# A change to a kernel

A Trainium2 kernel in raw Bass. Each change is traced through the code before it is run; then its result is given, and at the end why.

## The inputs

From the reference program:

~~~python
D_MODEL = 2048
BATCH = 1
SEQ = 256
DEPTH = 2
A_WIDTH = D_MODEL // 2
B_WIDTH = D_MODEL - A_WIDTH
A_GROUPS = 8
A_GROUP_DIM = A_WIDTH // A_GROUPS
CHUNK = 128
CONV_WIDTH = 3
ATTN_HEAD_DIM = 128
ATTN_HEADS = D_MODEL // ATTN_HEAD_DIM
DILATED_BRANCHES = ((128, 1), (512, 4), (2048, 16))
ATTN_BLOCK = 128
ROPE_THETA = 10000.0
FFN_DIM = 4 * D_MODEL
N_EVEN = (DEPTH + 1) // 2
N_ODD = DEPTH // 2
RMS_EPS = 1e-6
LN_EPS = 1e-5
ROPE_DIM = 64
Q_BLOCK = 128
NORM_EPS = 1e-6
NEG_INF = -1e30
DA_HEADS = 4
DA_QK_DIM = 64
DA_V_DIM = 128
DA_WIDTH = DA_HEADS * DA_V_DIM
DA_SUBLN_EPS = 1e-5
SW_HEADS = 16
SW_KV_HEADS = 2
SW_HEAD_DIM = 64
SW_WINDOW = 128
SW_WIDTH = SW_HEADS * SW_HEAD_DIM
SW_KV_WIDTH = SW_KV_HEADS * SW_HEAD_DIM
MLA_HEADS = 4
MLA_NOPE_DIM = 128
MLA_ROPE_DIM = 64
MLA_V_DIM = 128
MLA_Q_RANK = 512
MLA_KV_RANK = 512
MLA_WIDTH = MLA_HEADS * MLA_V_DIM
D_MIX = DA_WIDTH + SW_WIDTH + MLA_WIDTH
D_IN = 5952
_drawn_inputs = setup_inputs
def setup_inputs(seed=0):
    out = dict(first_inputs(seed))
    for name, value in second_inputs(seed + 1).items():
        if name != "x":
            out[name + "_2"] = value
    return out
def setup_inputs(seed=0):
    import zlib
    import numpy as np
    out = dict(_drawn_inputs(seed))
    spreads = {}
    factors = {'pre_norm_w_2': 3.189,
     'post_norm_w_2': 4.845,
     'diff_lambda_q1_2': 3.382,
     'diff_lambda_k1_2': 3.653,
     'diff_lambda_q2_2': 8.0,
     'diff_lambda_k2_2': 4.761,
     'diff_subln_w_2': 8.0,
     'sink_logits_2': 7.836,
     'mla_q_norm_w_2': 8.0,
     'mla_kv_norm_w_2': 8.0}
    for name, (base, spread) in spreads.items():
        noise = np.random.default_rng([zlib.crc32(name.encode()), seed]).standard_normal(out[name].shape)
        drawn = base * np.exp(spread * noise) if base else spread * noise
        out[name] = jnp.asarray(drawn.astype(out[name].dtype))
    for name, factor in factors.items():
        out[name] = (out[name] * factor).astype(out[name].dtype)
    return out
~~~

## The kernel

This version passes the check below. Parts that the changes do not touch are left out, as marked.

~~~python
import math
import numpy as np
import concourse.bass as bass
from concourse import mybir
from contextlib import ExitStack
F32 = mybir.dt.float32
F32R = mybir.dt.float32r
I32 = mybir.dt.int32
ACT = mybir.ActivationFunctionType
ALU = mybir.AluOpType
AXIS_X = mybir.AxisListType.X
P = 128
TOKENS = 256
TB = TOKENS // P
D = 2048
KB = D // P
UNITS = 16
LAYERS = 2
A_BLOCKS = 8
HEADS = 16
FFN_QUARTERS = 4
DA_HEADS, SW_BLOCKS, MLA_HEADS = 4, 8, 4
N_MIX0 = 5 * A_BLOCKS
N_OUT = KB
N_MLP = FFN_QUARTERS * 2 * KB
N_QKV = 3 * HEADS
N_DA = 4 * DA_HEADS
N_KV = 4
N_SW = 2 * SW_BLOCKS
N_LATENT = 8
N_MLA = 2 * MLA_HEADS
N_LAYER2 = N_DA + N_KV + N_SW + N_LATENT + N_MLA + N_OUT
C_MIX0 = 0
C_OUT0 = C_MIX0 + N_MIX0
C_MLP0 = C_OUT0 + N_OUT
C_QKV = C_MLP0 + N_MLP
C_OUT1 = C_QKV + N_QKV
C_MLP1 = C_OUT1 + N_OUT
C_LAYER2 = C_MLP1 + N_MLP
CHUNKS = C_LAYER2 + LAYERS * N_LAYER2
SECTIONS = (C_MLP0, C_QKV, C_MLP1, C_LAYER2, C_LAYER2 + N_LAYER2)
AHEAD = 3
LOADED = CHUNKS + AHEAD
NORM_EPS = 1e-6
LN_EPS = 1e-5
# ... lines 46 to 51 stand in the diff
COLS = 3 * P
NORMS = 6
G_PRE = 0
G_POST = G_PRE + NORMS * KB
CONV = G_POST + NORMS * KB
Q_NORM = CONV + 3 * A_BLOCKS
KV_NORM = Q_NORM + LAYERS * LATENT
SUBLN = KV_NORM + LAYERS * LATENT
SINK = SUBLN + LAYERS
INV_FREQ = SINK + LAYERS * 16
SIGN = INV_FREQ + 1
LAM_INIT = SIGN + 1
N_COLS = LAM_INIT + 2 * LAYERS
def squares_pre(n):
    return 2 * KB * n
def squares_post(n):
    return 2 * KB * n + KB
def build(nc, stream, x_t, columns, lambdas, w_spatial, b_spatial, positions, tables, out):
    ctx = ExitStack()
    with ctx:
        def sb(name, shape, dt=F32):
            return ctx.enter_context(nc.sbuf_tensor(name, shape, dt))
        sems = {}
        def sem(name):
            if name not in sems:
                sems[name] = ctx.enter_context(nc.semaphore(name))
            return sems[name]
        with nc.sbuf_tensor("raw", [P, 4, UNITS * P], F32) as raw:
# ... lines 80 to 83 left out
        with nc.sbuf_tensor("x_squares", [P, KB, TOKENS], F32) as x_squares:
            pass
        inner = sb("inner", [P, KB, 2, TOKENS], F32R)
        h = sb("h", [P, KB, TOKENS])
        with nc.sbuf_tensor("branch", [P, KB, TOKENS], F32) as branch:
            pass
        with nc.sbuf_tensor("latent", [P, 2 * LATENT, 2, TOKENS], F32R) as latent:
            pass
        sb("branch_or_latent", [P, KB, TOKENS])
        a_v = branch[:, 0:8, :].rearrange("p a b -> p (a b)").rearrange("p (n f) -> p n f", n=TB)
        spatial = branch[:, 8:12, :].rearrange("p a b -> p (a b)").rearrange("p (g t) -> p g t", g=A_BLOCKS)
        bias_s = branch[:, 12:16, :].rearrange("p a b -> p (a b)").rearrange("p (g t) -> p g t", g=A_BLOCKS)
        col = sb("col", [P, N_COLS])
        consts = sb("consts", [P, 2 * P + 3 * COLS + 2 * TOKENS])
        ident = consts[:, 0:P]
        ones = consts[:, P:2 * P]
        mask_dil = consts[:, 2 * P:2 * P + COLS]
        mask_causal = consts[:, 2 * P + COLS:2 * P + 2 * COLS]
        mask_window = consts[:, 2 * P + 2 * COLS:2 * P + 3 * COLS]
        rope1 = consts[:, 2 * P + 3 * COLS:].rearrange("p (a t) -> p a t", a=2)
        rope_q = rope1
        rope2 = sb("rope2", [P, 2, TOKENS])
        rope_s = sb("rope_s", [P, 2, TOKENS])
        y = sb("y", [P, 2, TOKENS])
        scaled = sb("scaled", [P, 2, TOKENS])
        source = sb("source", [P, 2, TOKENS])
        sq = sb("sq", [P, 2, TOKENS])
# ... lines 111 to 116 stand in the diff
        swapped = sb("swapped", [P, TOKENS])
        turned = sb("turned", [P, TOKENS])
        q_t = sb("q_t", [P, TOKENS])
        k_t = sb("k_t", [P, TOKENS])
        v_t = sb("v_t", [P, TOKENS])
        v_nat = sb("v_nat", [P, TB, P])
        kw_t = sb("kw_t", [P, TOKENS])
        vw_nat = sb("vw_nat", [P, TB, P])
        kr_t = sb("kr_t", [P, TOKENS])
        qr_t = kw_t
        gate = sb("gate", [P, TOKENS])
        tanh_g = sb("tanh_g", [P, TOKENS])
        normed = source[:, 1, :]
        prob = sb("prob", [P, 2, COLS])
        prob_t = sb("prob_t", [P, 2, COLS])
        conv_in = prob[:, 0, 0:TOKENS + 2]
        bn = prob[:, 1, 0:TB * 12].rearrange("p (n k f) -> p n k f", n=TB, k=2)
        lam_vectors = prob_t[:, :, 0:256]
        small = sb("small", [P, 74])
        minus_half = sb("minus_half", [P, TB])
        def neg_max(bank, t=None):
            return small[:, 2 * bank:2 * bank + 2] if t is None else small[:, 2 * bank + t:2 * bank + t + 1]
        def denom(bank, t=None):
            return small[:, 4 + 2 * bank:6 + 2 * bank] if t is None else small[:, 4 + 2 * bank + t:5 + 2 * bank + t]
        def inverse(bank, t=None):
            return small[:, 8 + 2 * bank:10 + 2 * bank] if t is None else small[:, 8 + 2 * bank + t:9 + 2 * bank + t]
# ... lines 143 to 151 left out
        score = [psum_bank(f"score{i}") for i in range(2)]
        head_out = psum_bank("head_out")
        extra = psum_bank("extra")
# ... lines 155 to 173 left out
        def _(sp):
# ... lines 175 to 194 left out
            for m, c in enumerate(SECTIONS):
# ... lines 196 to 213 left out
            for part in range(4):
                b = part * KB // 4
                sp.wait_ge(sem("h_ready"), KB * (NORMS - 1) + b + KB // 4)
# ... lines 217 to 219 left out
        def _(pe):
# ... lines 221 to 251 left out
            def product_last(c, s, x, m):
# ... lines 253 to 264 left out
                pe.wait_ge(sem("square_added"), squares_post(m) + KB - 1)
                column_sums(sum_sq[:, :], True, False)
# ... lines 267 to 287 left out
            def product_early(c, split0, late, order=None, hooks=None):
                order = order or list(range(KB))
                early = KB - late
                first_of[0] = order[0]
                for s in range(3):
                    pe.wait_ge(high_ready, c + s + 1)
                    pe.wait_ge(summed, c + s - 3)
                    for i, kt in enumerate(order[:early]):
# ... lines 296 to 298 left out
                            pe.wait_ge(sem("inner_ready"), split0 + i + 1)
                        high_unit(s, kt, inner)
                for s in range(3):
                    pe.wait_ge(low_ready, c + s + 1)
                    for kt in order[:early]:
                        low_unit(s, kt, inner, False)
                    for i, kt in enumerate(order[early:]):
                        if s == 0:
                            pe.wait_ge(sem("inner_ready"), split0 + early + i + 1)
                        high_unit(s, kt, inner)
                    for kt in order[early:]:
                        mm = low_unit(s, kt, inner, kt == order[-1])
                    mm.then_inc(product_done, 1)
            def column_sums(part, first, last):
                for n in range(TB):
                    mm = nc.tensor.matmul(extra[:, TOKENS + n:TOKENS + n + 1], part[:, n * P:(n + 1) * P],
                                          ones[:, 0:1], start=(first and n == 0), stop=last, skip_group_check=True)
                return mm
            def sum_over_features(part, done):
                column_sums(part, True, True).then_inc(sem(done), 1)
            def spread(r):
                pe.wait_ge(sem("root_ready"), r + 1)
                for n in range(TB):
                    mm = nc.tensor.matmul(extra[:, n * P:(n + 1) * P], root_of[:, n:n + 1].to_broadcast([P, P]), ident,
                                          start=True, stop=True, skip_group_check=True)
                mm.then_inc(sem("spread_done"), 1)
# ... lines 325 to 331 stand in the diff
                spread(r)
            def scores(u, bank, pairs, q_ready):
                q_ready()
                pe.wait_ge(sem("prob_t_ready"), at(u - 1))
                for (lo, hi, t0) in ((0, P, 0), (P, COLS, P)):
                    for i, (q, k) in enumerate(pairs):
                        mm = nc.tensor.matmul(score[bank][:, lo:hi], q[:, t0:t0 + P], k[:, 0:hi - lo],
                                              start=(i == 0), stop=(i == len(pairs) - 1))
                mm.then_inc(sem("scores_done"), 1)
            def turn_prob(u, bank, count=1):
                pe.wait_ge(sem("prob_ready"), u + count)
                for lo, to in ((0, 0), (P, P), (2 * P, 2 * P)):
                    mm = nc.tensor.transpose(score[bank][:, to:to + P], prob[:, bank, lo:lo + P], ident)
                mm.then_inc(sem("prob_turned"), count)
            def turn_value(v, o):
                pe.wait_ge(sem("v_scaled"), v + 1)
                pe.wait_ge(sem("out_read"), at(o))
                for n in range(TB):
                    mm = nc.tensor.transpose(head_out[:, TOKENS + n * P:TOKENS + (n + 1) * P],
                                             v_t[:, n * P:(n + 1) * P], ident)
                mm.then_inc(sem("v_turned"), 1)
            def weigh(u, bank, values, o, v=None, part=(0, P), count=1, last=True):
                pe.wait_ge(sem("prob_t_ready"), u + count)
                if v is not None:
                    pe.wait_ge(sem("v_ready"), v + 1)
                pe.wait_ge(sem("out_read"), at(o))
# ... lines 358 to 368 left out
            def out_section(c0, split0, late, m, order=None, hooks=None):
                product_early(c0, split0, late, order, hooks)
# ... lines 371 to 375 left out
            def mlp_section(c0, split0, n, r, m):
                def quarter(q, first, last):
# ... lines 378 to 387 left out
                    with pe.Fori(1, KB // 4 - int(last)) as i:
                        for s in range(4):
                            product(c + 4 * i + s, s, inner)
                    if last:
# ... lines 392 to 407 left out
            def stat_of_input():
                pe.wait_ge(sem("tables_landed"), 16)
                pe.wait_ge(sem("square_added"), KB)
                column_sums(sum_sq[:, :], True, False)
                column_sums(turned[:, :], False, True).then_inc(sem("stat_done"), 1)
# ... lines 413 to 486 left out
            for l in range(LAYERS):
# ... lines 488 to 496 left out
                def diff_stat(hd):
                    pe.wait_ge(sem("head_squared"), DA_HEADS * l + hd + 1)
                    pe.wait_ge(sem("scale_ready"), 5 + 7 * l + hd)
                    sum_over_features(head_sq, "stat_done")
# ... lines 501 to 561 left out
                def latent_stat(i):
                    pe.wait_ge(sem("latent_squared"), 2 * LATENT * l + i + 1)
                    pe.wait_ge(sem("scale_ready"), 9 + 7 * l + i // LATENT)
                    for n in range(TB):
                        mm = nc.tensor.matmul(extra[:, TOKENS + n:TOKENS + n + 1], latent_sq[:, i % 2, n * P:(n + 1) * P],
# ... lines 567 to 615 left out
                    if hd > 1:
                        hooks[9] = lambda: mla_weigh(hd - 2)
                    product(c + 2 * hd, (2 * hd) % 4, xs, hooks=hooks)
                    if hd == 0:
                        spread(r0 + 6)
                    latent_products(c + 2 * hd + 1, (2 * hd + 1) % 4, hd)
                    if hd:
                        mla_turns(hd - 1)
                hd = MLA_HEADS - 1
                out_section(c + N_MLA, 160 + KB * l, 2, 4 + l, hooks={
                    9: lambda: mla_weigh(hd - 1), 14: lambda: mla_scores(hd), 34: lambda: mla_turns(hd),
                    41: lambda: mla_weigh(hd)})
            stat_post(NORMS - 1, 23)
        @block.scalar
        def _(act):
            def high(c, s, units=UNITS):
                act.wait_ge(landed[s], (c - s) * 4 + 16)
                nc.scalar.activation(w_high[:, s, 0:units * P], raw[:, s, 0:units * P], ACT.Copy)\
                    .then_inc(high_ready, 1)
            def ahead(c, s, units=UNITS):
                high(c + AHEAD, (s + AHEAD) % 4, units)
            def square(src, k, s, ready):
                ready()
                act.wait_ge(sem("square_added"), at(k - 1))
                nc.scalar.activation(sq[:, s % 2, :], src, ACT.Square).then_inc(sem("squared"), 1)
            def input_high(n, b):
                nc.scalar.activation(xs[:, b, 0, :], h[:, b, :], ACT.Copy,
                                     scale=column(G_PRE + KB * n + b)).then_inc(sem("xs_high"), 1)
            def norm_input(n, c):
# ... lines 645 to 651 stand in the diff
                nc.scalar.activation(dyn(branch, b), dyn(branch, b), ACT.Copy, scale=column(G_POST + KB * m + b))\
                    .then_inc(sem("gained"), 1)
            def out_section(c0, m, more=True):
                def one(i, s):
                    c = c0 + 4 * i + s
                    if more or not isinstance(i, int) or not s:
                        ahead(c, s)
                    square(dyn(branch, 4 * i + s), squares_post(m) + 4 * i + s, s,
                           lambda: act.wait_ge(summed, c + 1))
                    gain(m, 4 * i + s)
                def last(b, s):
                    if more:
                        ahead(c0 + b, s)
                    square(acc[s][:, 0:TOKENS], squares_post(m) + b, s,
                           lambda: act.wait_ge(product_done, c0 + b + 1))
                    nc.scalar.activation(branch[:, b, :], acc[s][:, 0:TOKENS], ACT.Copy,
                                         scale=column(G_POST + KB * m + b)).then_inc(sem("gained"), 1)
                with act.Fori(0, KB // 4 - 1) as i:
                    for s in range(4):
                        one(i, s)
                for s in range(3):
                    one(KB // 4 - 1, s)
                last(KB - 1, 3)
            def split_high(src, b, s):
                act.wait_ge(sem("source_ready"), src + 1)
                nc.scalar.activation(dyn2(inner, b, 0), source[:, s, :], ACT.Copy).then_inc(sem("inner_high"), 1)
            def mlp_section(c0, src0, m, after_first=None):
                def quarter(q, first, last):
# ... lines 680 to 690 left out
                    def one(i, s):
# ... lines 692 to 694 left out
                        if last:
                            square(dyn(branch, b), squares_post(m) + b, s,
# ... lines 697 to 700 left out
                    with act.Fori(0, KB // 4 - int(last)) as i:
                        for s in range(4):
                            one(i, s)
                    if last:
                        for s in range(3):
                            one(KB // 4 - 1, s)
                        square(branch[:, KB - 1, :], squares_post(m) + KB - 1, 3,
# ... lines 708 to 715 left out
            def swap(rot, c, s, half, to=swapped, free=None):
# ... lines 717 to 719 left out
            def exchange(src, half, to=swapped):
                for a in range(0, P, half):
                    b = a + half if (a // half) % 2 == 0 else a - half
                    cp = nc.scalar.activation(to[a:a + half, :], src[b:b + half, :], ACT.Copy)
                cp.then_inc(sem("swapped_ready"), 1)
            def exp_scores(u, bank, sink=None):
                act.wait_ge(sem("negmax_ready"), u + 1)
                for t, (lo, hi) in enumerate(((0, P), (P, COLS))):
# ... lines 728 to 732 left out
            def copy_prob(u, bank, count=1):
                act.wait_ge(sem("prob_turned"), u + count)
                nc.scalar.activation(prob_t[:, bank, :], score[bank][:, 0:COLS], ACT.Copy)\
                    .then_inc(sem("prob_t_ready"), count)
            def copy_value(v, to):
                act.wait_ge(sem("v_turned"), v + 1)
                nc.scalar.activation(to[:, :, :], head_out[:, TOKENS:].rearrange("p (n f) -> p n f", n=TB), ACT.Copy)\
                    .then_inc(sem("v_ready"), 1)
            act.wait_ge(sem("half_set"), 1)
            nc.scalar.activation(sq[:, 0, 0:TB], minus_half[:, :], ACT.Copy)
            act.wait_ge(sem("columns_landed"), 16)
            half = UNITS * P // 2
            for b in range(KB):
# ... lines 746 to 748 left out
                if b == 3:
                    act.wait_ge(sem("first_landed"), 16)
                    nc.scalar.activation(w_high[:, 0, 0:half], raw[:, 0, 0:half], ACT.Copy).then_inc(sem("first_high"), 1)
                if b == 7:
                    act.wait_ge(landed[0], 16)
                    nc.scalar.activation(w_high[:, 0, half:], raw[:, 0, half:], ACT.Copy).then_inc(high_ready, 1)
            high(1, 1)
            high(2, 2)
            for part in range(2):
                k = part * KB // 2
                nc.scalar.activation(x_squares[:, k:k + KB // 2, :], h[:, k:k + KB // 2, :], ACT.Square)\
                    .then_inc(sem("squared"), KB // 2)
            def copy_av(j):
                act.wait_ge(sem("av_turned"), j + 1)
                nc.scalar.activation(a_v[:, :, j * P:(j + 1) * P],
                                     head_out[:, 0:TOKENS].rearrange("p (n f) -> p n f", n=TB), ACT.Copy)\
                    .then_inc(sem("av_copied"), 1)
            def gelu_av(j):
                act.wait_ge(sem("av_scaled"), j + 1)
                act.wait_ge(sem("av_turned"), at(j - 1))
                nc.scalar.activation((q_t, k_t)[j % 2][:, :], scaled[:, j % 2, :], ACT.Gelu_apprx_tanh)\
# ... lines 770 to 778 left out
            def gating(j, first):
                c = A_BLOCKS + 4 * j
                for s in range(4):
                    if first and s == 0:
                        copy_av(A_BLOCKS - 1)
                    if s == 3:
                        act.wait_ge(sem("au_scaled"), j + 1)
                        act.wait_ge(sem("source_ready"), at(2 * j))
                        nc.scalar.activation(k_t[:, :], scaled[:, 1, :], ACT.Gelu_apprx_tanh)\
# ... lines 788 to 806 left out
            def head_high(hd):
                act.wait_ge(sem("head_done"), hd + 1)
                nc.scalar.activation(dyn2(inner, hd, 0), head_out[:, 0:TOKENS], ACT.Copy)\
# ... lines 810 to 839 left out
            for l in range(LAYERS):
# ... lines 841 to 843 left out
                def gate_tanh(g):
                    act.wait_ge(sem("gate_scaled"), gate0 + g + 1)
                    nc.scalar.activation(tanh_g[:, :], scaled[:, 1, :], ACT.Tanh, scale=0.5)\
                        .then_inc(sem("tanh_ready"), 1)
                def diff_square(hd):
                    act.wait_ge(sem("head_done"), done0 + hd + 1)
                    nc.scalar.activation(head_sq[:, :], head_out[:, 0:TOKENS], ACT.Square)\
# ... lines 851 to 909 left out
                for i in range(N_LATENT):
# ... lines 911 to 914 left out
                    nc.scalar.activation(latent[:, i, 0, :], scaled[:, i % 2, :], ACT.Copy,
                                         scale=latent_gain(l, i)).then_inc(sem("latent_high"), 1)
                    if i > 1:
                        act.wait_ge(sem("latent_counted"), N_LATENT * l + i - 1)
                    nc.scalar.activation(latent_sq[:, i % 2, :], scaled[:, i % 2, :], ACT.Square)\
                        .then_inc(sem("latent_squared"), 1)
                    if i == 1:
                        split_high(src0 + 11, 11, 0)
                c = c + N_LATENT
                for hd in range(MLA_HEADS):
                    s = (2 * hd) % 4
                    if hd > 1:
                        split_high(src0 + 10 + hd, 10 + hd, 0)
                    if hd:
                        exp_scores(u0 + 23 + hd, (hd - 1) % 2)
                    ahead(c + 2 * hd, s)
                    gate_tanh(12 + hd)
                    act.wait_ge(product_done, c + 2 * hd + 2)
                    act.wait_ge(sem("rot_sin"), rot0 + 18 + hd)
                    exchange(acc[(s + 3) % 4][:, TOKENS:], 32)
                    if hd:
                        copy_value(v0 + 4 + hd, v_nat)
                        copy_prob(u0 + 23 + hd, (hd - 1) % 2)
                    ahead(c + 2 * hd + 1, s + 1)
                split_high(src0 + 14, 14, 0)
                exp_scores(u0 + 27, 1)
                copy_value(v0 + 8, v_nat)
                copy_prob(u0 + 27, 1)
                split_high(src0 + 15, 15, 0)
                out_section(c + N_MLA, 4 + l, l < LAYERS - 1)
        @block.gpsimd
        def _(pool):
            def add_squares(k0, stats=None, count=KB):
                pool.wait_ge(sem("squared"), k0 + 2)
                pool.wait_ge(sem("square_added"), k0)
                if stats is not None:
                    pool.wait_ge(sem("stat_done"), stats)
                nc.gpsimd.tensor_tensor(sum_sq[:, :], sq[:, 0, :], sq[:, 1, :], ALU.add)\
                    .then_inc(sem("square_added"), 2)
                for b in range(2, count):
                    pool.wait_ge(sem("squared"), k0 + b + 1)
# ... lines 956 to 961 stand in the diff
                nc.gpsimd.tensor_tensor(root_of, mean_of, minus_half[:, :], ALU.pow).then_inc(sem("root_ready"), 1)
            nc.gpsimd.memset(minus_half[:, :], -0.5).then_inc(sem("half_set"), 1)
            nc.gpsimd.memset(conv_in[:, 0:2], 0.0).then_inc(sem("pad_set"), 1)
            pool.wait_ge(sem("half_set"), 1)
            root(0)
            pool.wait_ge(sem("spatial_landed"), 16)
            nc.gpsimd.affine_select(out=spatial, in_=spatial, compare_op=ALU.is_ge, fill=0.0, base=0,
                                    pattern=[[0, A_BLOCKS], [1, P]], channel_multiplier=-1)\
                .then_inc(sem("spatial_ready"), 1)
            pool.wait_ge(sem("av_var_ready"), 1)
            nc.gpsimd.tensor_tensor(av_root, av_var, minus_half[:, :], ALU.pow).then_inc(sem("av_root_ready"), 1)
# ... lines 973 to 988 stand in the diff
            def low(c, s, units=UNITS):
                dve.wait_ge(high_ready, c + 1)
                V.tensor_tensor(w_low[:, s, 0:units * P], raw[:, s, 0:units * P], w_high[:, s, 0:units * P],
                                ALU.subtract).then_inc(low_ready, 1)
            def ahead(c, s, units=UNITS):
                low(c + AHEAD, (s + AHEAD) % 4, units)
            def sum_halves(c, s, to=None):
                dve.wait_ge(product_done, c + 1)
                V.tensor_reduce(y[:, s % 2, :] if to is None else to, acc[s][:, :].rearrange("p (a t) -> p t a", a=2),
                                AXIS_X, ALU.add)\
                    .then_inc(summed, 1)
            def scale_by(to, c, s, scale, done):
                dve.wait_ge(summed, c + 1)
                V.tensor_tensor(to, y[:, s % 2, :], scale, ALU.mult).then_inc(sem(done), 1)
            def mean(r, count, eps, stat_sem, value):
                dve.wait_ge(sem(stat_sem), value)
                dve.wait_ge(sem("root_ready"), at(r))
                V.tensor_scalar(mean_of, extra[:, TOKENS:TOKENS + TB], 1.0 / count, eps, ALU.mult, ALU.add)\
                    .then_inc(sem("mean_ready"), 1)
            def scale_out(r, copied, to):
                dve.wait_ge(sem("spread_done"), r + 1)
                V.tensor_copy(to, extra[:, 0:TOKENS]).then_inc(sem("scale_ready"), 1)
                dve.wait_ge(sem("scale_ready"), copied + 1)
            def xs_low(n, b):
                dve.wait_ge(sem("xs_high"), KB * n + b + 1)
                V.scalar_tensor_tensor(out=xs[:, b, 1, :], in0=h[:, b, :], scalar=column(G_PRE + KB * n + b),
                                       in1=xs[:, b, 0, :], op0=ALU.mult, op1=ALU.subtract)\
                    .then_inc(sem("xs_ready"), 1)
            def norm(m, n, r, c):
# ... lines 1018 to 1034 stand in the diff
                if c is not None:
                    dve.wait_ge(summed, c - 1)
                    V.tensor_copy(unused, acc[3][:, 0:TB]).then_inc(summed, 1)
                for i in late:
                    xs_low(n, i)
                if c is not None:
                    low(c + 3, 3)
            def norm_scale(r, sd, copied, c=None):
                mean(r, D, NORM_EPS, "stat_done", sd + 1)
                if c is not None:
                    for s in range(2):
                        sum_halves(c + s, s)
                scale_out(r, copied, scale_pre[:, :])
            def first_rotations(c, rot, cos, table):
                V.tensor_tensor(scaled[:, 0, :], y[:, 0, :], table[:, 0, :], ALU.mult).then_inc(sem("rot_cos"), 1)
                V.tensor_tensor(scaled[:, 1, :], y[:, 1, :], table[:, 0, :], ALU.mult).then_inc(sem("rot_cos"), 1)
                for i, (halves, to) in enumerate(((swapped, q_t), (tanh_g, k_t))):
                    dve.wait_ge(sem("swapped_ready"), rot + i + 1)
                    dve.wait_ge(sem("rotated"), rot + i)
                    V.tensor_tensor(turned[:, :], halves[:, :], table[:, 1, :], ALU.mult).then_inc(sem("rot_sin"), 1)
                    dve.wait_ge(sem("rot_sin"), rot + i + 1)
                    dve.wait_ge(sem("rot_cos"), cos + i + 1)
                    V.tensor_tensor(to[:, :], scaled[:, i, :], turned[:, :], ALU.add).then_inc(sem("rotated"), 1)
            def split_low(split, b, s):
                dve.wait_ge(sem("inner_high"), split + 1)
                V.tensor_tensor(dyn2(inner, b, 1), source[:, s, :], dyn2(inner, b, 0), ALU.subtract)\
                    .then_inc(sem("inner_ready"), 1)
            def out_section(c0, more=True):
                def one(i, s):
                    c = c0 + 4 * i + s
                    sum_halves(c, s, dyn(branch, 4 * i + s))
# ... lines 1066 to 1074 left out
            def mlp_section(c0, split0, up0):
                def quarter(q, first, last):
                    def up_four(i, first_four):
                        for s in range(4):
# ... lines 1079 to 1082 left out
                            scale_by(scaled[:, s % 2, :], c, s, scale_pre[:, :], "up_scaled")
                            dve.wait_ge(sem("up_scaled"), up + 1)
                            V.scalar_tensor_tensor(out=source[:, s % 2, :], in0=scaled[:, s % 2, :], scalar=0.0,
                                                   in1=scaled[:, s % 2, :], op0=ALU.max, op1=ALU.mult)\
# ... lines 1087 to 1094 left out
                    def one(i, s):
                        b = 4 * i + s
                        c = c0 + 2 * KB * q + KB + b
                        if first:
                            sum_halves(c, s, dyn(branch, b))
                        else:
                            sum_halves(c, s)
                            dve.wait_ge(summed, c + 1)
                            V.tensor_tensor(dyn(branch, b), dyn(branch, b), y[:, s % 2, :], ALU.add)\
                                .then_inc(sem("down_added"), 1)
                        ahead(c, s)
                    with dve.Fori(0, KB // 4 - int(last)) as i:
                        for s in range(4):
                            one(i, s)
                    if last:
# ... lines 1110 to 1114 left out
                        V.tensor_tensor(branch[:, KB - 1, :], branch[:, KB - 1, :], acc[3][:, 0:TOKENS], ALU.add)\
# ... lines 1116 to 1120 left out
            def rotate_cos(c, s, table):
                dve.wait_ge(summed, c + 1)
                V.tensor_tensor(scaled[:, 0, :], y[:, s % 2, :], table[:, 0, :], ALU.mult).then_inc(sem("rot_cos"), 1)
            def rotate(rot, cos, table, to, free):
                dve.wait_ge(sem("swapped_ready"), rot + 1)
                V.tensor_tensor(turned[:, :], swapped[:, :], table[:, 1, :], ALU.mult).then_inc(sem("rot_sin"), 1)
# ... lines 1127 to 1129 left out
                V.tensor_tensor(to[:, :], scaled[:, 0, :], turned[:, :], ALU.add).then_inc(sem("rotated"), 1)
            def mask_max(u, bank, mask, scale, neg_sink=None):
                dve.wait_ge(sem("scores_done"), u + 1)
                dve.wait_ge(sem("prob_turned"), at(u - 1))
                V.scalar_tensor_tensor(out=prob[:, bank, :], in0=score[bank][:, 0:COLS], scalar=scale, in1=mask,
                                       op0=ALU.mult, op1=ALU.add).then_inc(sem("masked"), 1)
                dve.wait_ge(sem("masked"), u + 1)
                for t, (lo, hi) in enumerate(((0, P), (P, COLS))):
# ... lines 1138 to 1143 left out
            def normalise(u, bank, sink=None):
                dve.wait_ge(sem("exp_ready"), 2 * u + 2)
                if sink is not None:
                    dve.wait_ge(sem("sink_ready"), sink + 1)
                    V.tensor_tensor(denom(bank), denom(bank), exp_sink(bank), ALU.add).then_inc(sem("sink_added"), 1)
# ... lines 1149 to 1151 left out
                for t, (lo, hi) in enumerate(((0, P), (P, COLS))):
                    op = V.tensor_scalar(prob[:, bank, lo:hi], prob[:, bank, lo:hi], inverse(bank, t), None, ALU.mult)
# ... lines 1154 to 1156 left out
            for b in range(KB):
                xs_low(0, b)
# ... lines 1159 to 1168 left out
            for part, to in enumerate((sum_sq, turned)):
                k = part * KB // 2
                dve.wait_ge(sem("squared"), k + KB // 2)
                V.tensor_reduce(to[:, :], x_squares[:, k:k + KB // 2, :].rearrange("p k t -> p t k"), AXIS_X, ALU.add)\
                    .then_inc(sem("square_added"), KB // 2)
            def scale_av(j):
                dve.wait_ge(sem("av_gelu"), at(j - 1))
                scale_by(scaled[:, j % 2, :], j, j, scale_pre[:, :], "av_scaled")
# ... lines 1177 to 1187 left out
            def gating(j, first):
# ... lines 1189 to 1192 left out
                if first:
# ... lines 1194 to 1201 left out
                    V.tensor_scalar(av_var, av_moments[:, 1:4:2], LN_EPS, None, ALU.add).then_inc(sem("av_var_ready"), 1)
# ... lines 1203 to 1206 left out
                scale_by(scaled[:, 1, :], c + 1, 1, scale_pre[:, :], "bx_scaled")
                dve.wait_ge(sem("bx_scaled"), j + 1)
                dve.wait_ge(sem("gc_ready"), j + 1)
                V.tensor_tensor(conv_in[:, 2:], scaled[:, 1, :], v_t[:, :], ALU.mult).then_inc(sem("conv_in_ready"), 1)
                dve.wait_ge(sem("conv_in_ready"), j + 1)
                V.tensor_scalar(q_t[:, :], conv_in[:, 0:TOKENS], column(CONV + j), None, ALU.mult)\
                    .then_inc(sem("tap"), 1)
                for tap in (1, 2):
                    dve.wait_ge(sem("tap"), 3 * j + tap)
                    V.scalar_tensor_tensor(out=q_t[:, :], in0=conv_in[:, tap:tap + TOKENS],
                                           scalar=column(CONV + A_BLOCKS * tap + j), in1=q_t[:, :],
                                           op0=ALU.mult, op1=ALU.add).then_inc(sem("tap"), 1)
                ahead(c + 1, 1)
                dve.wait_ge(sem("mix_done"), at(j))
                for n in range(TB):
                    src = a_v[:, n, :].rearrange("p (j f) -> p j f", f=P)
                    op = V.tensor_scalar(v_nat[:, n, :], dyn(src, j), av_moments[:, 2 * n:2 * n + 1],
                                         av_root[:, n:n + 1], ALU.subtract, ALU.mult)
                op.then_inc(sem("av_staged"), 1)
                sum_halves(c + 2, 2)
                scale_by(scaled[:, 0, :], c + 2, 2, scale_pre[:, :], "gb_scaled")
                dve.wait_ge(sem("gb_scaled"), j + 1)
                dve.wait_ge(sem("tap"), 3 * j + 3)
                V.tensor_tensor(source[:, 0, :], scaled[:, 0, :], q_t[:, :], ALU.mult).then_inc(sem("source_ready"), 1)
# ... lines 1231 to 1233 left out
                scale_by(scaled[:, 1, :], c + 3, 3, scale_pre[:, :], "au_scaled")
                dve.wait_ge(sem("mix_done"), j + 1)
                for n in range(TB):
                    op = V.tensor_tensor(turned[:, n * P:(n + 1) * P], head_out[:, n * P:(n + 1) * P], dyn(bias_s, j),
                                         ALU.add)
# ... lines 1239 to 1241 left out
                V.tensor_tensor(source[:, 1, :], k_t[:, :], turned[:, :], ALU.mult).then_inc(sem("source_ready"), 1)
# ... lines 1243 to 1260 left out
            link(V.tensor_scalar(kw_t[:, :], kw_t[:, :], column(INV_FREQ), None, ALU.mult))
            for i, (turn, shift) in enumerate(((0.25, math.pi / 2), (0.0, 0.0))):
                link(V.tensor_scalar(kr_t[:, :], kw_t[:, :], 1.0 / two_pi, turn, ALU.mult, ALU.add))
                link(V.tensor_scalar(kr_t[:, :], kr_t[:, :], round_to_int, None, ALU.add))
                link(V.tensor_scalar(kr_t[:, :], kr_t[:, :], round_to_int, None, ALU.subtract))
                link(V.scalar_tensor_tensor(out=rope2[:, i, :], in0=kr_t[:, :], scalar=-pi_high, in1=kw_t[:, :],
                                            op0=ALU.mult, op1=ALU.add))
                for part in (-pi_mid, -pi_low):
                    link(V.scalar_tensor_tensor(out=rope2[:, i, :], in0=kr_t[:, :], scalar=part, in1=rope2[:, i, :],
                                                op0=ALU.mult, op1=ALU.add))
                link(V.tensor_scalar(rope2[:, i, :], rope2[:, i, :], shift, limit, ALU.add, ALU.min))
# ... lines 1272 to 1275 left out
            for i in range(2):
                link(V.tensor_tensor(products[:, :, i], pairs[:, :, i, 0], pairs[:, :, i, 1], ALU.mult))
            V.tensor_reduce(lam_dot, tanh_g[:, :].rearrange("p (i f) -> p i f", f=64), AXIS_X, ALU.add)\
                .then_inc(sem("dots_ready"), 1)
            V.tensor_scalar(neg_sinks, col[:, SINK:SINK + 16 * LAYERS], -1.0, None, ALU.mult).then_inc(sem("sinks_ready"), 1)
            V.tensor_tensor(subln_gain, col[:, SUBLN:SUBLN + LAYERS], col[:, LAM_INIT + LAYERS:LAM_INIT + 2 * LAYERS],
                            ALU.mult).then_inc(sem("gains_ready"), 1)
# ... lines 1283 to 1288 left out
            def scaled_tables(table, to, scale, done, count):
                for i in range(2):
                    op = V.tensor_tensor(to[:, i, :], table[:, i, :], scale, ALU.mult)
# ... lines 1292 to 1320 left out
            def head_low_out(hd):
                dve.wait_ge(sem("inner_high"), 80 + hd + 1)
                V.tensor_copy(source[:, 0, :], head_out[:, 0:TOKENS]).then_inc(sem("out_read"), 1)
                dve.wait_ge(sem("out_read"), hd + 1)
                V.tensor_tensor(dyn2(inner, hd, 1), source[:, 0, :], dyn2(inner, hd, 0), ALU.subtract)\
# ... lines 1326 to 1332 left out
            link(V.tensor_tensor(lam, lam, col[:, LAM_INIT:LAM_INIT + LAYERS], ALU.add))
            dve.wait_ge(sem("sine_ready"), 2)
            link(V.tensor_scalar(rope2[:, 1, :], rope2[:, 1, :], column(SIGN), None, ALU.mult))
# ... lines 1336 to 1341 left out
            for l in range(LAYERS):
# ... lines 1343 to 1348 left out
                def gate_in(c, s, g):
                    if not isinstance(g, int) or g:
                        dve.wait_ge(sem("tanh_ready"), gate0 + g)
                    scale_by(scaled[:, 1, :], c, s, scale_pre[:, :], "gate_scaled")
                def gate_out(g, to=gate[:, :], used=0):
                    dve.wait_ge(sem("tanh_ready"), gate0 + g + 1)
                    dve.wait_ge(sem("source_ready"), 144 + gate0 + g - used)
                    V.scalar_tensor_tensor(out=to, in0=tanh_g[:, :], scalar=1.0, in1=scaled[:, 1, :],
                                           op0=ALU.add, op1=ALU.mult).then_inc(sem("gate_ready"), 1)
                def diff_finish(hd):
                    scale_out(r0 + 1 + hd, 5 + 7 * l + hd, scale_lat[:, 0, :])
                    V.scalar_tensor_tensor(out=normed[:, :], in0=head_out[:, 0:TOKENS], scalar=dyn_col(subln_gain, l),
                                           in1=scale_lat[:, 0, :], op0=ALU.mult, op1=ALU.mult)\
# ... lines 1362 to 1364 left out
                    V.scalar_tensor_tensor(out=source[:, 0, :], in0=normed[:, :], scalar=0.5, in1=gate[:, :],
                                           op0=ALU.mult, op1=ALU.mult).then_inc(sem("source_ready"), 1)
                def finish(o, g, done, gate_of=gate[:, :]):
# ... lines 1368 to 1371 left out
                    V.scalar_tensor_tensor(out=source[:, 0, :], in0=normed[:, :], scalar=0.5, in1=gate_of,
                                           op0=ALU.mult, op1=ALU.mult).then_inc(sem("source_ready"), 1)
                def combine(hd):
# ... lines 1375 to 1378 left out
                    V.tensor_scalar(inverse(1), inverse(1), dyn_col(lam, l), None, ALU.mult).then_inc(sem("lam_inverse"), 1)
                    dve.wait_ge(sem("lam_inverse"), DA_HEADS * l + hd + 1)
                    for t, (lo, hi) in enumerate(((0, P), (P, COLS))):
                        op = V.tensor_scalar(prob[:, 1, lo:hi], prob[:, 1, lo:hi], inverse(1, t), None, ALU.mult)
                    op.then_inc(sem("second_scaled"), 1)
                    dve.wait_ge(sem("second_scaled"), DA_HEADS * l + hd + 1)
                    for t, (lo, hi) in enumerate(((0, P), (P, COLS))):
                        op = V.scalar_tensor_tensor(out=prob[:, 0, lo:hi], in0=prob[:, 0, lo:hi], scalar=inverse(0, t),
                                                    in1=prob[:, 1, lo:hi], op0=ALU.mult, op1=ALU.subtract)
                    op.then_inc(sem("prob_ready"), 2)
                def diff_mean(hd):
                    mean(r0 + 1 + hd, P, SUBLN_EPS, "stat_done", sd0 + hd + 2)
# ... lines 1391 to 1475 left out
                for i in range(N_LATENT):
# ... lines 1477 to 1481 left out
                    scale_by(scaled[:, i % 2, :], c + i, i, scale_pre[:, :], "latent_scaled")
# ... lines 1483 to 1487 left out
                    V.scalar_tensor_tensor(out=latent[:, i, 1, :], in0=scaled[:, i % 2, :], scalar=latent_gain(l, i),
                                           in1=latent[:, i, 0, :], op0=ALU.mult, op1=ALU.subtract)\
# ... lines 1490 to 1497 left out
                mla_gates = [gate[:, :], step[:, 0, :]]
# ... lines 1499 to 1502 left out
                for hd in range(MLA_HEADS):
# ... lines 1504 to 1523 left out
                    V.tensor_tensor(q_t[:, :], acc[s + 1][:, 0:TOKENS], scale_lat[:, 0, :], ALU.mult)
                    V.tensor_tensor(k_t[:, :], acc[s + 1][:, TOKENS:], scale_lat[:, 1, :], ALU.mult)\
                        .then_inc(sem("nope_ready"), 1)
                    V.tensor_tensor(turned[:, :], swapped[:, :], rope_q[:, 1, :], ALU.mult).then_inc(sem("rot_sin"), 1)
                    dve.wait_ge(sem("v_turned"), v0 + 5 + hd)
                    V.tensor_tensor(v_t[:, :], acc[s3][:, 0:TOKENS], scale_lat[:, 1, :], ALU.mult)\
                        .then_inc(sem("v_scaled"), 1)
                    V.tensor_tensor(scaled[:, 0, :], acc[s3][:, TOKENS:], rope_q[:, 0, :], ALU.mult).then_inc(summed, 1)
                    dve.wait_ge(summed, c_u + 1)
                    dve.wait_ge(sem("rot_sin"), rot0 + 19 + hd)
                    V.tensor_tensor(qr_t[:, :], scaled[:, 0, :], turned[:, :], ALU.add).then_inc(sem("rotated"), 1)
# ... lines 1535 to 1542 left out
            norm(NORMS - 1, None, 23, None)
def weight_stream(w_in_ab, w_out_ab, w_qkv, w_o, w_up, w_down, w_in_2, w_uq_2, w_ukv_2, w_out_2):
# ... lines 1545 to 1549 left out
    def blocks(w, first, count=1, width=P):
        for i in range(count):
            put(w[:, first + width * i:first + width * (i + 1)])
    w = w_in_ab[0]
    width = A_BLOCKS * P
    blocks(w, width, A_BLOCKS)
    for j in range(A_BLOCKS):
        for part in (3, 4, 2, 0):
            blocks(w, part * width + P * j)
# ... lines 1559 to 1599 left out
def per_feature(sink_logits_2, gains_pre, gains_post, conv_w, q_norm, kv_norm, subln):
    col = np.zeros((P, N_COLS), np.float32)
    for i, g in enumerate(gains_pre):
        col[:, G_PRE + KB * i:G_PRE + KB * (i + 1)] = g.reshape(KB, P).T
    for i, g in enumerate(gains_post):
# ... lines 1605 to 1660 left out
~~~

## The check

Each version is built for the chip and then run in the instruction-level simulator with its race detector on. The run must end, and the outputs must be finite and agree with the reference within bounds. A version can fail by a data race, a semaphore race, a deadlock, NaN or inf, wrong values, a read of memory that it has not written, or a refusal by the build. The simulator fills memory that was never written with NaN and refuses most reads of bytes that still belong to an earlier tile.

## Change 1, to the kernel above

~~~diff
--- before.py
+++ after.py
@@ -46,6 +46,7 @@
 SUBLN_EPS = 1e-5
 MASKED = -1e30
 NORM_GROUPS = [(0, 1), (1, 1)] + [(b, 2) for b in range(2, KB, 2)]
+POOL_STEPS = (6, 10, 14)
 STAT_AT, SPREAD_AT = 0, 6
 LATE = 4
 LATENT = 4
@@ -111,6 +112,7 @@
         sum_sq = sb("sum_sq", [P, TOKENS])
         step = sb("step", [P, 2, TOKENS])
         latent_sq = step
+        square_pairs, pair_sums, pool_steps = (sq, source), y, (step, scaled)
         head_sq = step[:, 0, :]
         scale_pre = sb("scale_pre", [P, TOKENS])
         scale_lat = sb("scale_lat", [P, 2, TOKENS])
@@ -325,7 +327,8 @@
             def stat_pre(n, copied):
                 pe.wait_ge(sem("scale_ready"), at(copied))
                 pe.wait_ge(sem("square_added"), squares_pre(n) + KB)
-                sum_over_features(sum_sq[:, :], "stat_done")
+                column_sums(pair_sums[:, 0, :], True, False)
+                column_sums(pair_sums[:, 1, :], False, True).then_inc(sem("stat_done"), 1)
             def stat_post(m, r):
                 pe.wait_ge(sem("squared"), squares_post(m) + KB)
                 column_sums(sq[:, 1, :], False, True).then_inc(sem("square_added"), 1)
@@ -645,7 +648,10 @@
                 for b in range(KB):
                     act.wait_ge(sem("h_ready"), KB * (n - 1) + b + 1)
                     input_high(n, b)
-                    square(h[:, b, :], squares_pre(n) + b, b, lambda: None)
+                    if b % 2:
+                        act.wait_ge(sem("square_added"), squares_pre(n) + max(b - 3, 0))
+                        nc.scalar.activation(square_pairs[b // 2 % 2][:, :, :], h[:, b - 1:b + 1, :], ACT.Square)\
+                            .then_inc(sem("squared"), 2)
                 high(c + 3, 3)
             def gain(m, b):
                 act.wait_ge(sem("squared"), squares_post(m) + b + 1)
@@ -956,6 +962,30 @@
                     pool.wait_ge(sem("square_added"), k0 + b)
                     nc.gpsimd.tensor_tensor(sum_sq[:, :], sum_sq[:, :], sq[:, b % 2, :], ALU.add)\
                         .then_inc(sem("square_added"), 1)
+            def pool_step(m, i):
+                b = POOL_STEPS[i]
+                if i == 0:
+                    pool.wait_ge(sem("scale_copied"), m + 1)
+                if i > 1:
+                    pool.wait_ge(sem("h_ready"), KB * m + POOL_STEPS[i - 2] + 2)
+                pool.wait_ge(sem("gained"), KB * m + b + 2)
+                nc.gpsimd.tensor_tensor(pool_steps[i % 2][:, :, :], branch[:, b:b + 2, :],
+                                        swapped[:, :].unsqueeze(1).to_broadcast([P, 2, TOKENS]), ALU.mult)\
+                    .then_inc(sem("pool_stepped"), 1)
+            def add_pairs(k0, first, last):
+                for j in range(first, last):
+                    pool.wait_ge(sem("squared"), k0 + 2 * j + 2)
+                    pool.wait_ge(sem("square_added"), k0 + 2 * j if j > 1 else k0)
+                    nc.gpsimd.tensor_tensor(pair_sums[:, :, :], square_pairs[0][:, :, :] if j == 1 else pair_sums[:, :, :],
+                                            square_pairs[j % 2][:, :, :], ALU.add)\
+                        .then_inc(sem("square_added"), 4 if j == 1 else 2)
+            def steps_and_squares(m, n):
+                pool_step(m, 0)
+                add_pairs(squares_pre(n), 1, 2)
+                pool_step(m, 1)
+                add_pairs(squares_pre(n), 2, 4)
+                pool_step(m, 2)
+                add_pairs(squares_pre(n), 4, 8)
             def root(r):
                 pool.wait_ge(sem("mean_ready"), r + 1)
                 pool.wait_ge(sem("spread_done"), at(r))
@@ -973,16 +1003,18 @@
             for m in range(3):
                 add_squares(squares_post(m), m + 1, KB - 1)
                 root(2 * m + 1)
-                add_squares(squares_pre(m + 1))
+                steps_and_squares(m, m + 1)
                 root(2 * m + 2)
             for l in range(LAYERS):
                 add_squares(squares_post(3 + l), 4 + 5 * l, KB - 1)
                 root(7 + 8 * l)
-                add_squares(squares_pre(4 + l))
+                steps_and_squares(3 + l, 4 + l)
                 for i in range(7):
                     root(8 + 8 * l + i)
             add_squares(squares_post(NORMS - 1), 14, KB - 1)
             root(23)
+            for i in range(len(POOL_STEPS)):
+                pool_step(NORMS - 1, i)
         @block.vector
         def _(dve):
             V = nc.vector
@@ -1018,17 +1050,28 @@
                 mean(r, D, NORM_EPS, "square_added", squares_post(m) + KB)
                 dve.wait_ge(sem("spread_done"), r + 1)
                 late = []
-                for i, (b, width) in enumerate(NORM_GROUPS):
+                stepped_blocks, ring = (KB - 2 * len(POOL_STEPS)) * m, 0
+                for b, width in NORM_GROUPS:
                     scale = extra[:, 0:TOKENS].unsqueeze(1).to_broadcast([P, width, TOKENS])
-                    stepped = score[i % 2][:, 0:width * TOKENS].rearrange("p (a t) -> p a t", a=width)
-                    dve.wait_ge(sem("gained"), KB * m + b + width)
-                    V.tensor_tensor(stepped, branch[:, b:b + width, :], scale, ALU.mult)\
-                        .then_inc(sem("step_ready"), width)
-                    if late:
-                        xs_low(n, late.pop(0))
-                    dve.wait_ge(sem("step_ready"), KB * m + b + width)
+                    stepped = score[ring % 2][:, 0:width * TOKENS].rearrange("p (a t) -> p a t", a=width)
+                    if b in POOL_STEPS:
+                        k = POOL_STEPS.index(b)
+                        stepped = pool_steps[k % 2][:, :, :]
+                        if late:
+                            xs_low(n, late.pop(0))
+                        dve.wait_ge(sem("pool_stepped"), len(POOL_STEPS) * m + k + 1)
+                    else:
+                        dve.wait_ge(sem("gained"), KB * m + b + width)
+                        V.tensor_tensor(stepped, branch[:, b:b + width, :], scale, ALU.mult)\
+                            .then_inc(sem("step_ready"), width)
+                        stepped_blocks, ring = stepped_blocks + width, ring + 1
+                        if late:
+                            xs_low(n, late.pop(0))
+                        dve.wait_ge(sem("step_ready"), stepped_blocks)
                     V.tensor_tensor(h[:, b:b + width, :], h[:, b:b + width, :], stepped, ALU.add)\
                         .then_inc(sem("h_ready"), width)
+                    if b == 0:
+                        V.tensor_copy(swapped[:, :], extra[:, 0:TOKENS]).then_inc(sem("scale_copied"), 1)
                     for i in late:
                         xs_low(n, i)
                     late = list(range(b, b + width)) if c is not None else []
~~~

### Trace

**Step 1. Hunks in order.**
- Constant `POOL_STEPS = (6, 10, 14)`.
- Aliases: `square_pairs = (sq, source)`, `pair_sums = y`, `pool_steps = (step, scaled)`. Nothing is allocated.
- PE `stat_pre`: four matmuls over the two halves of `y` into `extra` columns 256 and 257, instead of two over `sum_sq`.
- ACT `norm_input`: one Square per two blocks, `squared` += 2.
- Pool: new `pool_step`, `add_pairs` and `steps_and_squares`; new semaphores `scale_copied` and `pool_stepped`.
- Pool main line: `steps_and_squares` replaces the pre-norm `add_squares`; three `pool_step` calls follow `root(23)`.
- DVE `norm`: groups 6, 10 and 14 take the Pool's product; `swapped` receives a copy of `extra`; `step_ready` and the score-bank ring are renumbered.

**Step 2. Semaphore `squared`.** With k0 = `squares_pre(n)` = 32n, the eight Squares add 2 each, giving k0+16 = `squares_post(n)`. `add_pairs` waits k0+2j+2: j=1 waits k0+4 (blocks 0 to 3), j=4 waits k0+10, j=7 waits k0+16. Each equals exactly the Squares it reads.

**Step 3. Semaphore `square_added`.** j=1 waits k0 and adds 4; j=2 waits k0+4 and ends at k0+6; j=3 waits k0+6; j=7 waits k0+14 and ends at k0+16. `stat_pre` waits k0+16. The sum is sq + source at j=1, then one pair each for j=2..7, so all 16 blocks are counted once.

**Step 4. Can ACT overwrite a pair too early?** Its wait is `max(b - 3, 0)`. At b=5 (j=2, `sq`) it waits k0+2, which only the jump to k0+4 meets, so j=1 has finished reading `sq` and `source`. At b=7 (`source`) it waits k0+4. At b=9 (`sq`) it waits k0+6, after j=2. At b=15 (`source`) it waits k0+12, after j=5. At b=1 the wait k0 covers PE's read of `sq[:, 1, :]` in `stat_post`, whose increment brings the count to `squares_post(m)+KB` = k0. In the following post section `square` waits on `at(k - 1)`. The helper's body is left out, but for a count of k0+15 only the final jump to k0+16 can meet it.

**Step 5. Is `source` free at b=3?** Its earlier consumers are DVE and ACT. ACT's wait `h_ready` ≥ 16(n-1)+4 comes from DVE work behind the printed DVE readers of `source`, whose results fed the products preceding this norm. ACT's own reads in `split_high` are covered by that same wait: DVE's `split_low` waits `inner_high` before those `h_ready` increments. Afterwards DVE writes `source` in a new section only from values scaled by `scale_pre`, which `norm_scale` writes after waiting `stat_done`; that follows the last Pool add.

**Step 6. `y`.** Pool's first write follows `squared` ≥ k0+4, hence DVE's `h_ready` in this norm, behind its earlier reads of `y`. The next DVE write is `sum_halves(c + s, s)` inside `norm_scale` where `c` is given, and otherwise a `sum_halves` after `norm_scale`; either way it is placed after `mean(... "stat_done", sd + 1)`. `stat_done` rides on PE's last matmul, and the skill's TensorE page states that matmuls complete in order. The `y` reads are closed on both sides, as far as the printed calls show.

**Step 7. Accumulation in `extra`.** The first matmul has start=True and clears the bank's bits; column 257 then overwrites because its bit is clear; the second `column_sums` has start=False and adds to both columns. This agrees with the skill's PSUM page on bits cleared per bank and quadrant. Clearing does not erase data, and DVE's reads of the spread scale are over: `square_added` = k0+16 requires every `h_ready`, and the copy into `swapped` precedes all but the first of those on DVE.

**Step 8. `swapped`.** DVE writes it after group 0 and increments `scale_copied` to m+1; Pool waits exactly that. Could ACT write it while Pool reads? ACT's following work in the norm is `norm_input` and `high`; its exchanges come after `h_ready` reaches 16(m+1), and DVE reached that only behind `pool_stepped` ≥ 3m+3. Earlier ACT exchanges were awaited by DVE through `swapped_ready`. No overlap follows.

**Step 9. `step` and `scaled`.** Pool step 0 writes `step` after `scale_copied`, so the earlier gate and statistic uses have fed completed products. Step 1 writes `scaled`, issued behind that same wait, with `gained` ≥ 16m+12. Step 2 rewrites `step` and waits `h_ready` ≥ 16m+8: groups 0, 1, 2, 4 and 6 add 1+1+2+2+2 = 8, so DVE's add for block 6 has finished. The consumer waits are `pool_stepped` 3m+1, 3m+2 and 3m+3.

**Step 10. Branch.** Pool reads `branch[:, b:b + 2, :]` after `gained` ≥ 16m+b+2, the value ACT's gain on the second block gives. Later DVE writes to `branch` lie behind DVE's `pool_stepped` waits.

**Step 11. Is there a cycle?** Pool order is step 0, j=1, step 1, j=2 and 3, step 2, j=4..7.
- DVE at b=6 runs `xs_low(n, 4)`, needing ACT past Square 3, which waits only k0. It then waits for step 0.
- At b=8, `xs_high` of block 6 needs Square 5, hence j=1, whose squares cover h blocks 0..3.
- At b=10, step 1 needs no later h. At b=12, `xs_high` of block 10 needs Square 9, hence j=2, with h 0..5.
- At b=14, block 12 needs Square 11 and `square_added` k0+8, hence j=3, with squares of 6 and 7; those follow step 0. Step 2 then needs only h block 7.
- Adds 4..7 follow without holding DVE's final group.

No cycle appears.

**Step 12. `step_ready` and ring.** `stepped_blocks` starts at 10m. Groups 0, 1, 2, 4, 8 and 12 add 1+1+2+2+2+2 = 10, so m=1 starts at 10 and the final norm ends at 60. Score banks run 0, 1, 0, 1, 0, 1. The `for i in late` loop no longer shares a name with the ring index.

**Step 13. Final norm.** m=5: Pool waits `scale_copied` ≥ 6, and DVE has made six copies. With c None, `late` stays empty. Steps 16 to 18 match the `pool_stepped` waits. Output waits on `h_ready` remain monotonic.

**Step 14. Operands.** Pool touches only SBUF (`branch`, `swapped`, `step`, `scaled`, `sq`, `source`, `y`), all fp32. DVE's add has at most one PSUM input. The `[P, 2, TOKENS]` shapes match.

**Step 15. Weighing.** No fault was found. The riskiest access is Pool's accumulation in `y`, shared with DVE's half sums; `mean(r, D, NORM_EPS, "stat_done", sd + 1)` before `sum_halves` closes it. Hidden call sites between `norm` and `norm_scale` are the remaining uncertainty. The forecast is a pass.

Verdict before the run: it passes the check (chance of passing: 85 in 100).

### Result

The version passed the check. It also gave the right result on a Trainium2 chip.

## Why change 1 passed

A near version failed with a data race:

~~~text
PsumBankConflict: PSUM bank conflict (core 0): DVE READ(extra) and the earlier Activation READ(extra) both use PSUM bank 7, partitions 0-31, and nothing orders them: the earlier instruction is Activation instruction #152 and engine DVE is only synchronized with Activation instructions through #150.
Prior Instruction I-11817 : ACT Activation wait:S[spread_done]>=2 out=[dt.float32@swapped_set:[[256, 128], [1, 256]]] in=[dt.float32@extra_set:[[512, 128], [1, 256]], 0, 1, 0] func=ActivationFunctionType.Copy  update:S[scale_copied]++1
[cut]
~~~

From that version to this one (the hunks that bear on the fault; 2 others are left out):

~~~diff
--- before.py
+++ after.py
@@ -645,9 +645,5 @@
                 nc.scalar.activation(xs[:, b, 0, :], h[:, b, :], ACT.Copy,
                                      scale=column(G_PRE + KB * n + b)).then_inc(sem("xs_high"), 1)
-            def copy_scale(r):
-                act.wait_ge(sem("spread_done"), r + 1)
-                nc.scalar.activation(swapped[:, :], extra[:, 0:TOKENS], ACT.Copy).then_inc(sem("scale_copied"), 1)
             def norm_input(n, c):
-                copy_scale(2 * n - 1 if n < 4 else 8 * n - 25)
                 for b in range(KB):
                     act.wait_ge(sem("h_ready"), KB * (n - 1) + b + 1)
@@ -953,5 +949,4 @@
                 split_high(src0 + 15, 15, 0)
                 out_section(c + N_MLA, 4 + l, l < LAYERS - 1)
-            copy_scale(23)
         @block.gpsimd
         def _(pool):
@@ -1076,4 +1071,6 @@
                     V.tensor_tensor(h[:, b:b + width, :], h[:, b:b + width, :], stepped, ALU.add)\
                         .then_inc(sem("h_ready"), width)
+                    if b == 0:
+                        V.tensor_copy(swapped[:, :], extra[:, 0:TOKENS]).then_inc(sem("scale_copied"), 1)
                     for i in late:
                         xs_low(n, i)
~~~

The most fragile addition is the extra reader of `extra`. Pool cannot access PSUM, so the scale has to be copied into `swapped` by another engine.

In the near version ACT's `copy_scale` made that copy, waiting only for `spread_done` ≥ 2 (r = 1, m = 0). DVE waits for the same count in `norm`, then reads `extra[:, 0:TOKENS]` as `scale` for its own groups. The message names this pair: ACT READ against DVE READ of `extra`, bank 7, partitions 0-31, with DVE ordered behind ACT only through #150 while the copy is #152. Which DVE group is meant is not printed; likely an early one.

The deciding rule is in the Trainium skill's PSUM page and the message agrees: two engines may not access one bank and quadrant at once, read against read included.

Here `V.tensor_copy(swapped[:, :], extra[:, 0:TOKENS])` sits in DVE's own queue after block 0's add, so both readers of the scale are one engine. Pool takes the scale only from `swapped`, after `scale_copied` ≥ m+1. PE's next write to `extra`, in `stat_pre`, waits for `square_added` ≥ k0+16, which Pool reaches only after that wait. The removed `copy_scale(23)` had the same shape in the final norm (not run to a message).

The trace in hindsight. The forecast was right. Step 7 comes nearest to deciding it: it orders DVE's copy out of `extra` before PE's sums. No step asks whether another engine reads that bank beside DVE, which is the near version's fault; step 8 treats only `swapped`. The recount agrees: additions of 4 and then six of 2 give 16, `step_ready` ends at 60, and `pool_stepped` ends at 18. Steps 4, 5, 6 and 9 rest partly on left-out lines or on calls not printed, for `at`, for the earlier uses of `source`, `step` and `scaled`, and for what lies between `norm` and `norm_scale`. The pass settles those doubts for the simulator, and the chip run gave the right result.

To carry over. When a change adds a copy out of PSUM to feed an engine that cannot read it, list every engine that reads or writes that bank over the same span, and check that a wait orders each pair of accesses by two engines, reads against reads included; two reads by one engine need none.
